# A change to a kernel

A Trainium2 kernel in raw Bass. Each change is traced through the code before it is run; then its result is given, and at the end why.

## The inputs

From the reference program:

~~~python
D_MODEL = 1024
BATCH = 1
SEQ = 512
DEPTH = 2
CHUNK = 64
HGRN_BLOCK = 16
SB_BLOCK = 128
N_EVEN = (DEPTH + 1) // 2
N_ODD = DEPTH // 2
A_HEADS = 4
A_DK = 128
A_DV = 128
A_QK = A_HEADS * A_DK
A_V = A_HEADS * A_DV
B_HEADS = 4
B_HD = 128
B_WIDTH = B_HEADS * B_HD
P_EVEN = 2 * A_QK + 2 * A_V + 3 * B_WIDTH
MIX_EVEN = A_V + B_WIDTH
C_HEADS = 8
C_DQK = 64
C_DV = 128
C_QK = C_HEADS * C_DQK
C_V = C_HEADS * C_DV
C_CONV = 4
P_ODD = 2 * C_QK + 2 * C_V + 2 * C_HEADS
FFN_DIM = 2816
FFN_CONV = 3
EPS = 1e-6
DEPTH_2 = 1
HEAD_DIM = 64
N_HEADS = D_MODEL // HEAD_DIM
N_HEADS_A = N_HEADS // 2
N_HEADS_B = N_HEADS - N_HEADS_A
DILATED_CONFIGS = ((128, 1), (512, 4), (2048, 16))
BLOCK = 128
KV_RANK = D_MODEL // 8
IDX_HEADS = 8
IDX_DIM = 64
IDX_SCALE = (IDX_HEADS * IDX_DIM) ** -0.5
TOPK_MAX = 256
D_FF = -(-8 * D_MODEL // (3 * 256)) * 256
D_IN = sum(SPLITS)
_drawn_inputs = setup_inputs
def setup_inputs(seed=0):
    out = dict(first_inputs(seed))
    for name, value in second_inputs(seed + 1).items():
        if name != "x":
            out[name + "_2"] = value
    return out
def setup_inputs(seed=0):
    import zlib
    import numpy as np
    out = dict(_drawn_inputs(seed))
    spreads = {}
    factors = {'norm_mix_g': 4.187,
     'norm_ffn_g': 4.337,
     'hgrn_norm_g': 7.382,
     'odd_conv_b': 7.48,
     'odd_norm_g': 8.0,
     'ffn_conv_b': 5.152,
     'b_ada_2': 3.361,
     'g_attn_2': 3.771,
     'kv_norm_g_2': 8.0,
     'g_ffn_2': 8.0,
     'g_final_2': 2.791}
    for name, (base, spread) in spreads.items():
        noise = np.random.default_rng([zlib.crc32(name.encode()), seed]).standard_normal(out[name].shape)
        drawn = base * np.exp(spread * noise) if base else spread * noise
        out[name] = jnp.asarray(drawn.astype(out[name].dtype))
    for name, factor in factors.items():
        out[name] = (out[name] * factor).astype(out[name].dtype)
    return out
~~~

## The kernel

This version passes the check below. Parts that the changes do not touch are left out, as marked.

~~~python
from contextlib import ExitStack
import numpy as np
import concourse.bass as bass
from concourse import mybir
F32 = mybir.dt.float32
F32R = mybir.dt.float32r
U8 = mybir.dt.uint8
ALU = mybir.AluOpType
ACT = mybir.ActivationFunctionType
ds = bass.ds
P = 128
D = 1024
T = 512
KT = D // P
NTB = T // P
FF = 2816
FT = FF // P
EPS = 1e-6
CHUNK = 1024
RAW = 2
SPL = 4
TRI = sum(T - P * i for i in range(NTB))
NEG = -1e30
TAKEN = -3e38
TOPK = min(256, T // 4)
N_HEADS = 16
COLS = [("ada_b", 144), ("norm_mix_g", 16), ("norm_ffn_g", 16), ("hgrn_g", 4),
        ("oconv_w", 32), ("oconv_b", 8), ("onorm_g", 8), ("fconv_w", 132), ("fconv_b", 44),
        ("final_g", 8), ("g_attn", 8), ("kv_g", 1), ("g_ffn", 8), ("g_final", 8), ("eps", 1), ("gate_b", 2)]
COL = {}
NCOL = 0
for _name, _n in COLS:
    COL[_name] = NCOL
    NCOL += _n
PHASES = [("even_in", 28, (9, 9, 5, 5)), ("even_out", 8, (2, 2, 2, 2)), ("ffn0", 44, (11, 11, 11, 11)),
          ("down0", 24, (2, 2, 2, 2)), ("odd_in", 24, (4, 4, 4, 4)), ("odd_out", 8, (2, 2, 2, 2)),
          ("ffn1", 44, (11, 11, 11, 11)), ("down1", 24, (2, 2, 2, 2)), ("idx_in", 6, (2, 2, 1, 1)),
          ("attn_in", 16, (5, 5, 3, 3)), ("attn_out", 8, (2, 2, 2, 2)), ("ffn2", 44, (11, 11, 11, 11)),
          ("down2", 24, (2, 2, 2, 2))]
N0, G0 = {}, {}
NCHUNK = 0
_g = (1, 1, 1, 1)
for _name, _n, _u in PHASES:
    N0[_name], G0[_name] = NCHUNK, _g
    NCHUNK += _n
    _g = tuple(a + b for a, b in zip(_g, _u))
ADA_EARLY = 16
ADA_SLOTS = 4
WARM = (2, 4, 4, 14)
DOWN = (8, 8, 6)
OFF_I = [0, 512, 1024, 896]
OFF_J = [896, 1024, 512, 0]
BANK_I = [(0, 0), (1, 0), (2, 0), (1, 384)]
BANK_J = [(1, 384), (2, 0), (1, 0), (0, 0)]
def slopes():
    s = 2.0 ** (-8.0 * (np.arange(N_HEADS, dtype=np.float32) + 1.0) / N_HEADS)
    return [float(v) for v in s[0::2]], [float(v) for v in s[1::2]]
SLOPE_A, SLOPE_B = slopes()
PAIR_J = [[(1, 384), (2, 0), (1, 0), (0, 0)], [(4, 384), (2, 256), (4, 0), (3, 0)]]
SCORE_ORDER = [(0, 3), (1, 3), (0, 1), (1, 2), (0, 2), (1, 1), (0, 0), (1, 0)]
PIECES = [((0, 0, 0),), ((0, 1, 0), (0, 3, 384)), ((1, 0, 0),), ((1, 1, 0), (1, 3, 384)), ((0, 2, 0), (1, 2, 256))]
IDX_SCALE = 512.0 ** -0.5
# ... lines 63 to 70 stand in the diff
         ("neg", 128), ("zero", 128), ("dist", 512), ("logmult", 512), ("sel", 1024), ("selcol", 64)]
CST = {}
NCONST = 0
for _name, _n in CONST:
    CST[_name] = NCONST
    NCONST += _n
NMASK = 11
def constants():
    p = np.arange(128)[:, None]
    f = np.arange(128)[None, :]
    c = np.zeros((128, NCONST), np.float32)
    c[:, CST["ident"]:][:, :128] = (p == f)
    c[:, CST["ones"]:][:, :128] = 1.0
    c[:, CST["neg_incl"]:][:, :128] = -(p >= f).astype(np.float32)
    c[:, CST["neg_ones"]:][:, :128] = -1.0
    c[:, CST["after"]:][:, :128] = (f > p)
    c[:, CST["neg"]:][:, :128] = NEG
    u = np.arange(512)[None, :]
    dist = p + 384 - u
    c[:, CST["dist"]:][:, :512] = dist
    mult = (dist >= 0) * ((dist <= 128).astype(int) + (dist % 4 == 0) + (dist % 16 == 0))
    c[:, CST["logmult"]:][:, :512] = np.where(mult > 0, np.log(np.maximum(mult, 1)), NEG)
    for h in range(8):
        c[:, CST["selcol"] + 9 * h] = 1.0
        c[h, CST["sel"] + 128 * h:CST["sel"] + 128 * h + 128] = 1.0
        c[32 + h, CST["sel"] + 128 * h:CST["sel"] + 128 * h + 128] = 1.0
    m = np.zeros((128, NMASK, 128), np.float32)
    x = (p ^ f) * (f > p)
    for lv in range(7):
        m[:, lv] = x >= 2 ** lv
    m[:, 7] = p == f
    m[:, 8] = f > p
    m[:, 9] = p >= f
    m[:, 10] = p > f
    return c, m.reshape(128, NMASK * 128).astype(np.uint8)
class Link:
    def __init__(self, eng, sem):
        self.eng, self.sem, self.n = eng, sem, 0
    def __call__(self, ins):
        ins.then_inc(self.sem, 1)
        self.n = self.n + 1
        self.eng.wait_ge(self.sem, self.n)
# ... lines 113 to 115 left out
    def left(self, count, per):
        self.n = self.base + count * per
def build(nc, x_in, wstream, adastream, c_in, cols_in, const_in, mask_in, gatew_in, wuk_in, wuv_in, out):
    with ExitStack() as ctx:
# ... lines 120 to 125 left out
        whi = [sb(f"w_hi{s}", [P, CHUNK], F32R) for s in range(SPL)]
        wlo = [sb(f"w_lo{s}", [P, CHUNK], F32R) for s in range(SPL)]
# ... lines 128 to 141 left out
        G = [ctx.enter_context(nc.psum_tensor(f"gemm{i}", [P, T], F32)) for i in range(4)]
        M = [ctx.enter_context(nc.psum_tensor(f"mix{i}", [P, T], F32)) for i in range(4)]
        normps = M[2]
        rstdps = M[3]
        def const(name, n=128, rows=P):
            return cst[0:rows, CST[name]:CST[name] + n]
# ... lines 148 to 158 left out
        with ExitStack() as r:
# ... lines 160 to 168 left out
            E1 = [QKP[:, TRI * i:TRI * i + TRI] for i in range(3)]
            PP = [work[:].rearrange("p a t -> p (a t)")[:, 0:TRI], PT[:, 12:16, :].rearrange("p a t -> p (a t)")[:, 0:TRI]]
            AO8 = PT[:, 12:14, :].rearrange("p a (b t) -> p (a b) t", b=2)
            AO9 = KK
            SETS = [(G[2], G[3], M[3][:, 0:256]), (M[0], M[1], M[2][:, 0:256]), (G[0], G[1], M[3][:, 256:512]),
# ... lines 174 to 178 left out
            def stick_parts(h):
                return [(slice(512 * b, min(512 * b + 512, TRI)), SETS[h][b][:, 0:512 if b < 2 else 256]) for b in range(3)]
        with ExitStack() as r:
            sb("o_over_h", [P, 2 * KT * T], F32, r)
            NUM = ada_raw[:].rearrange("p s (a t) -> p (s a) t", t=T)
            OE = sb("o_e", [P, 2, TRI], F32, r)
            OW = sb("o_w", [P, 2, TRI], F32, r)
# ... lines 186 to 207 left out
        with ExitStack() as r:
            sb("b_over_h", [P, 2 * KT * T], F32, r)
            T2 = sb("b_t2", [P, 18, T], F32, r)
            VA = sb("b_va", [P, NTB, T], F32, r)
            SC = sb("b_score", [P, TRI], F32, r)
            DL = sb("b_dist", [P, 1024], F32, r)
            BI = sb("b_bias", [P, 4, TRI], F32, r)
            zmem = ada_raw[:].rearrange("p s n -> p (s n)")
            Z = [zmem[:, TRI * i:TRI * i + TRI] for i in range(3)] + [cact[:].rearrange("p m n -> p (m n)")[:, 0:TRI]]
            PS = sb("b_pt", [P, 2, TRI], F32, r)
            VB = work
            SB5 = M + [G[3]]
            rows = sqacc
            wuk = sb("b_wuk", [P, 4, P], F32, r)
            wuv = sb("b_wuv", [P, T], F32, r)
            wi = sb("b_wi", [P, 32], F32, r)
            wirow = PS[0:8, 0, 0:T]
# ... lines 225 to 243 left out
        pe_done = sem("pe_done")
        gfree = [sem(f"gemm_free{i}") for i in range(4)]
# ... lines 246 to 263 left out
        S = {}
        def sig(name):
            if name not in S:
                S[name] = sem(name)
            return S[name]
# ... lines 269 to 274 left out
        def _(sp):
# ... lines 276 to 315 left out
            first = 4 * 45 + 2 * RAW
            with sp.Fori(0, (NCHUNK - first) // 4) as b:
                for u in range(4):
                    weights(4 * b + first + u, u % RAW, True)
            for u in range((NCHUNK - first) % 4):
                weights(first + (NCHUNK - first) // 4 * 4 + u, u % RAW, True)
# ... lines 322 to 326 left out
        def _(pool):
            def split_at(n, it, u, wait):
                s = u % SPL
                pool.wait_ge(raw_loaded[u % RAW], 16 * (4 // RAW) * it + 16 * (u // RAW) + 16)
                if wait:
                    pool.wait_ge(pe_done, n - SPL + 1)
# ... lines 333 to 338 left out
            for u in range(4):
                split_at(u, 0, u, u >= SPL)
# ... lines 341 to 346 left out
        def _(pe):
            def three(out_ap, w_h, w_l, r_h, r_l, first, last):
                pe.matmul(out_ap, w_h, r_h, start=first, stop=False)
                pe.matmul(out_ap, w_h, r_l, start=False, stop=False)
                return pe.matmul(out_ap, w_l, r_h, start=False, stop=last)
            def tile_chunk(n, s, bank, uses):
                pe.wait_ge(w_split, n + 1)
                pe.wait_ge(gfree[bank], uses)
                for k in range(KT):
                    mm = three(G[bank][:], whi[s][:, k * P:(k + 1) * P], wlo[s][:, k * P:(k + 1) * P],
                               Hhi[:, k, :], Hlo[:, k, :], k == 0, k == KT - 1)
                mm.then_inc(pe_done, 1)
            def token_body(n, s0, uses, between=None):
                for u in range(4):
                    if u and between is not None:
                        between(u)
                    s = (s0 + u) % SPL
                    pe.wait_ge(w_split, n + u + 1)
                    for j in range(NTB):
                        if u == 0:
                            pe.wait_ge(gfree[j], uses[j])
# ... lines 368 to 374 left out
                    mm.then_inc(pe_done, 1)
            def first_tiles(phase, fill, count=2, before={}):
                for u in range(count):
                    pe.wait_ge(gfree[u], G0[phase][u])
                for k in range(KT):
# ... lines 380 to 382 left out
                    for u in range(count):
                        if k == 0 and u % 2 == 0:
                            pe.wait_ge(w_split, N0[phase] + u + 2)
                        s = (N0[phase] + u) % SPL
                        mm = three(G[u][:], whi[s][:, k * P:(k + 1) * P], wlo[s][:, k * P:(k + 1) * P],
                                   Hhi[:, k, :], Hlo[:, k, :], k == 0, k == KT - 1)
                        if k == KT - 1:
                            mm.then_inc(pe_done, 1)
            def tiles(phase, bodies, done=0, wide=2):
                if done == 0 and phase in FILL:
                    first_tiles(phase, FILL[phase], wide)
                    for u in range(wide, 4):
                        tile_chunk(N0[phase] + u, (N0[phase] + u) % SPL, u, G0[phase][u])
                    first = 1
                else:
                    first = 0
                if bodies > first:
                    with pe.Fori(first, bodies) as i:
                        for u in range(4):
                            tile_chunk(4 * i + N0[phase] + 4 * done + u, (N0[phase] + u) % SPL, u, i + G0[phase][u] + done)
            def down(phase, p_fill):
                with pe.Fori(0, 2) as i:
                    c = 0
                    for m in range(4):
                        k = 0
                        pe.wait_ge(gfree[m], i + G0[phase][m])
                        for nk in DOWN:
                            pe.wait_ge(w_split, 12 * i + N0[phase] + c + 1)
                            for kk in range(nk):
                                if m == 0:
                                    pe.wait_ge(p_ready, FT * p_fill + k + 1)
                                s = (N0[phase] + c) % SPL
# ... lines 415 to 417 left out
                            mm.then_inc(pe_done, 1)
                            c += 1
            def keep_warm(n):
                for _ in range(n):
                    pe.matmul(M[0][:, 0:256], const("ones"), cst[:, 0:256], start=True, stop=True)
            def partial_sums(c0, tile, first, last):
                for j in range(NTB):
                    mm = pe.matmul(normps[:, c0 + j:c0 + j + 1], tile[:, j * P:(j + 1) * P], const("ones")[:, 0:1],
                                   start=first and j == 0, stop=last, skip_group_check=True)
# ... lines 427 to 440 left out
            def token_rows(ps, c0):
                for j in range(NTB):
                    mm = pe.matmul(ps[:, j * P:(j + 1) * P], rst[:, c0 + j:c0 + j + 1].broadcast_to([P, P]), const("ident"),
                                   start=True, stop=True)
                return mm
            def bcast(ps, count, c0=0):
                pe.wait_ge(rstd_ready, count)
# ... lines 448 to 466 left out
            def stick_z(h):
                if h == 0:
                    for u in (2, 3):
                        pe.wait_ge(gfree[u], G0["even_out"][u])
# ... lines 471 to 475 left out
                for u in range(2):
                    pe.wait_ge(gfree[u], G0["even_in"][u] + (6 + h if h < 2 else 9))
# ... lines 478 to 482 left out
                if h == 2:
                    pe.wait_ge(sig("stick_evict"), 1)
                    pe.wait_ge(gfree[1], G0["even_in"][1] + 9)
# ... lines 486 to 488 left out
            def stick_r(h, tiles_, done):
                pe.wait_ge(sig("stick_p"), h + 1)
                for i in tiles_:
                    w = T - P * i
                    bk = stick_bank(h, i)
                    mm = pe.matmul(bk, const("neg_incl"), PP[h % 2][:, OFF_I[i]:OFF_I[i] + w],
                                   start=False, stop=True, skip_group_check=True)
                    for j in range(i + 1, NTB):
                        wj = T - P * j
                        mm = pe.matmul(bk[:, w - wj:w], const("neg_ones"), PP[h % 2][:, OFF_I[j]:OFF_I[j] + wj],
# ... lines 499 to 501 left out
            def stick_o(h):
                pe.wait_ge(sig("stick_a"), h + 1)
                bk = SETS[h][0]
                for i in range(NTB):
                    w = T - P * i
                    mm = pe.matmul(bk[:, i * P:T], VT[:, 1, i, h * P:(h + 1) * P], E1[h % 3][:, OFF_I[i]:OFF_I[i] + w],
# ... lines 508 to 553 left out
            def scan_squares(h):
# ... lines 555 to 557 left out
                for j in range(NTB):
                    mm = pe.matmul(M[1][:, 4 * h + j:4 * h + j + 1], sqt[:, h % 2, j * P:(j + 1) * P], const("ones")[:, 0:1], start=True, stop=True)
# ... lines 560 to 567 left out
            def head_chunk(c):
                n = N0["even_in"] + 20 + c
                tile_chunk(n, n % SPL, c % 2, G0["even_in"][c % 2] + 5 + c // 2)
            tiles("even_in", 2, wide=4)
            token_body(N0["even_in"] + 8, N0["even_in"] + 8, [g + 2 for g in G0["even_in"]],
                       between=lambda u: level(u - 2) if u >= 2 else None)
            for c in range(12, 16):
                tile_chunk(N0["even_in"] + c, c % SPL, c % 4, G0["even_in"][c % 4] + 3)
                level(c - 10)
            token_body(N0["even_in"] + 16, N0["even_in"] + 16, [g + 4 for g in G0["even_in"]],
# ... lines 578 to 620 left out
            for k in range(KT):
                w = slice(GW * k, GW * k + GW)
                mm = three(M[2][0:GW, :], gw_hi[:, w], gw_lo[:, w], Hhi[:, k, :], Hlo[:, k, :], k == 0, k == KT - 1)
            mm.then_inc(sig("gate_mm"), 1)
            with pe.Fori(0, 2) as i:
                token_body(4 * i + N0["odd_in"] + 8, N0["odd_in"] + 8, [i + g + 2 for g in G0["odd_in"]])
            pe.wait_ge(sig("gate_scans"), 1)
            for j in range(NTB):
                mm = pe.transpose(M[0][:, 8 * j:8 * j + 8], GA[:, j * P:(j + 1) * P], const("ident")[0:8, 0:8])
            mm.then_inc(sig("gate_cols"), 1)
            def output_gate(c):
                n = N0["odd_in"] + 16 + c
# ... lines 633 to 635 left out
                for k in range(KT):
                    mm = three(M[3][:], whi[n % SPL][:, k * P:(k + 1) * P], wlo[n % SPL][:, k * P:(k + 1) * P],
                               Hhi[:, k, :], Hlo[:, k, :], k == 0, k == KT - 1)
                mm.then_inc(pe_done, 1)
# ... lines 640 to 643 left out
            def mscores(h):
                rows = slice(64 * (h % 2), 64 * (h % 2) + 64)
                if h == 0:
                    for u in range(4):
                        pe.wait_ge(gfree[u], G0["odd_out"][u])
# ... lines 649 to 651 left out
                for i in range(NTB):
                    b, o = BANK_I[i]
                    mm = pe.matmul(G[b][:, o:o + T - P * i], QK[rows, 4 + h // 2, i * P:(i + 1) * P], QK[rows, h // 2, i * P:T],
# ... lines 655 to 677 left out
            for j in range(NTB):
                mm = pe.transpose(M[2][:, 8 * j:8 * j + 8], GE[:, j * P:(j + 1) * P], const("ident")[0:8, 0:8])
# ... lines 680 to 693 left out
            def turn_sums():
                pe.wait_ge(sig("mabs"), 2)
                for j in range(NTB):
                    mm = pe.transpose(M[0][:, PAIR * j:PAIR * j + PAIR], GROWS[:, j * P:(j + 1) * P], const("ident")[0:PAIR, 0:PAIR])
                mm.then_inc(sig("msum_cols"), 1)
            def turn_inverses():
                pe.wait_ge(sig("minv_cols"), 1)
                for j in range(NTB):
                    mm = pe.transpose(M[0][0:8, j * P:(j + 1) * P], rms[:, 8 * j:8 * j + 8], const("ident"))
# ... lines 703 to 708 left out
                    minv_spread(h)
            pe.wait_ge(sig("gate_am"), 1)
            for h in range(8):
                if h + 1 < 8:
                    mmaxima(h + 1)
                output_gate(h)
                if h + 1 < 8:
                    mscores(h + 1)
                else:
                    minv_spread(0)
                    minv_spread(1)
                mvalues(h)
                if h == 7:
                    minv_spread(2)
                    minv_spread(3)
                if h == 0:
                    pe.wait_ge(sig("msums_zero"), 1)
                else:
                    pe.wait_ge(sig("msq"), h)
                pe.wait_ge(sig("mwsum"), h + 1)
                if h == EARLY_HEADS + 1:
                    pe.wait_ge(sig("mabs"), 1)
                if h >= 1:
                    msquares(h - 1)
                mdenominator(h)
            minv_spread(4)
            pe.wait_ge(sig("mnum"), 8)
            first_tiles("odd_out", FILL["odd_out"], count=WIDE_OUT,
                        before={1: last_squares, 2: turn_sums, 3: turn_inverses, 4: last_spreads})
            for u in range(WIDE_OUT, 4):
                tile_chunk(N0["odd_out"] + u, (N0["odd_out"] + u) % SPL, u, G0["odd_out"][u])
            for u in range(4):
                tile_chunk(4 + N0["odd_out"] + u, (N0["odd_out"] + u) % SPL, u, 1 + G0["odd_out"][u])
            norm(3)
            tiles("ffn1", 11)
            down("down1", 1)
            norm_scale(4)
            bc[0] += 1
            bcast(rstdps, bc[0] + 1, 8)
            keep_warm(WARM[2])
            first_tiles("idx_in", FILL["idx_in"])
            bc[0] += 1
# ... lines 751 to 790 stand in the diff
            for j in range(NTB):
                pe.wait_ge(sig("kb_copied"), j + 1)
                pe.matmul(M[j][:], T2[:, 5, j * P:(j + 1) * P], wuv[:], start=True, stop=True).then_inc(sig("vb_mm"), 1)
            token_body(N0["attn_in"] + 8, N0["attn_in"] + 8, [g + 2 for g in G0["attn_in"]])
            def scores(p):
                if p == 0:
                    pe.wait_ge(sig("vb_copied"), 4)
                    pe.wait_ge(gfree[3], G0["attn_out"][3])
                else:
                    if p == 4:
                        pe.wait_ge(gfree[1], G0["attn_out"][1])
                    pe.wait_ge(sig("att_z"), 2 * p)
                q0, k0 = (10, 14) if p < 4 else (6, 0)
                for a, j in SCORE_ORDER:
                    rows = slice(64 * a, 64 * a + 64)
                    b, o = PAIR_J[a][j]
                    if (a, j) == (1, 1):
                        pe.wait_ge(sig("att_half"), p + 1)
                    mm = pe.matmul(SB5[b][:, o:o + P * (j + 1)], T2[rows, q0 + p % 4, j * P:(j + 1) * P],
                                   T2[rows, k0 + p % 4, 0:P * (j + 1)], start=True, stop=True)
                    if (a, j) == (0, 1):
                        mm.then_inc(sig("att_half"), 1)
                    if j == 0:
                        mm.then_inc(sig(f"att_s{a}"), 1)
            def slot(p, c):
                n = 6 * p + c
                if n < 2:
                    pe.wait_ge(gfree[n], G0["attn_out"][n])
                else:
                    pe.wait_ge(sig("att_c"), n - 1)
            def turn(p, pieces):
                for c in pieces:
                    pe.wait_ge(sig("att_e"), 2 * p + (1 if c < 2 else 2))
                    slot(p, c)
                    for a, i, o in PIECES[c]:
                        z = Z[(2 * p + a) % 4]
                        for j in range(i, NTB):
                            mm = pe.transpose(G[c % 2][:, o + P * (j - i):o + P * (j - i) + P],
                                              z[:, OFF_J[j] + i * P:OFF_J[j] + (i + 1) * P], const("ident"))
                    mm.then_inc(sig("att_t"), 1)
            def inverse_rows(p):
                pe.wait_ge(sig("att_r"), p + 1)
                slot(p, 5)
                for j in range(NTB):
                    for a in range(2):
                        q = 8 * (p % 2) + 4 * a + j
                        mm = pe.matmul(G[1][64 * a:64 * a + 64, j * P:(j + 1) * P], rsm[:, q:q + 1].broadcast_to([P, 64]), const("ident"),
# ... lines 838 to 840 left out
            def values(p):
                if p == 0:
                    pe.wait_ge(gfree[2], G0["attn_out"][2])
# ... lines 844 to 855 left out
            for u in range(2):
                tile_chunk(N0["attn_in"] + 12 + u, (N0["attn_in"] + u) % SPL, u, G0["attn_in"][u] + 3)
            scores(1)
            for u in range(2):
                tile_chunk(N0["attn_in"] + 14 + u, (N0["attn_in"] + 2 + u) % SPL, u, G0["attn_in"][u] + 4)
# ... lines 861 to 874 left out
        def _(dve):
# ... lines 876 to 890 left out
            def residual(n, m, bank, gate):
                dve.wait_ge(pe_done, n + 1)
                dve.scalar_tensor_tensor(out=X[:, ds(m, 1), :].rearrange("p a t -> p (a t)"), in0=G[bank][:], scalar=modv[:, ds(gate + m, 1)],
                                         in1=X[:, ds(m, 1), :].rearrange("p a t -> p (a t)"), op0=ALU.mult, op1=ALU.add).then_inc(gfree[bank], 1)
            def add_square(r, m, slot, first):
                dve.wait_ge(sq_ready, m + KT * r + 1)
                if first:
# ... lines 898 to 945 left out
            for bank in range(4):
                dve.memset(rms[:, bank:bank + 1], 0.0).then_inc(gfree[bank], 1)
# ... lines 948 to 988 left out
            def stick_p(h):
# ... lines 990 to 992 left out
                for b, (part, bank) in enumerate(stick_parts(h)):
                    if h == 2 and b == 2:
                        dve.wait_ge(sig("stick_abs"), 1)
                    ins = dve.scalar_tensor_tensor(out=PP[h % 2][:, part], in0=bank, scalar=0.0, in1=E1[h % 3][:, part],
                                                   op0=ALU.max, op1=ALU.add)
                link(ins)
                for i in range(NTB):
                    o = slice(OFF_I[i], OFF_I[i] + P)
                    ins = dve.tensor_tensor(PP[h % 2][:, o], PP[h % 2][:, o], const("after"), ALU.mult)
                ins.then_inc(sig("stick_p"), 1)
            def stick_mask(h):
                dve.wait_ge(sig("stick_exp"), h + 1)
                for i in range(NTB):
                    ins = dve.copy_predicated(E1[h % 3][:, OFF_I[i]:OFF_I[i] + P], masks[:, 9, :], const("zero"))
# ... lines 1007 to 1092 left out
            def normed_x(r, g, bank=rstdps, done=False):
# ... lines 1094 to 1097 left out
                for k in range(KT):
                    dve.scalar_tensor_tensor(out=X[:, k, :], in0=X[:, k, :], scalar=g[:, k:k + 1], in1=bank[:],
                                             op0=ALU.mult, op1=ALU.mult).then_inc(sig("x_normed"), 1)
            def residual_tiles(phase, r, gate):
                dve.wait_ge(mod_added, gate // 4 - 1)
                for m in range(KT):
                    residual(N0[phase] + m, m, m % 4, gate)
# ... lines 1105 to 1115 left out
            def ffn(phase, f, conv, group=None, turn=0, c=None, groups=11):
                def bodies(begin, end, ada):
                    with dve.Fori(begin, end) as i:
                        for jj in range(2):
# ... lines 1120 to 1122 left out
                            if conv is not None:
# ... lines 1124 to 1127 left out
                                dve.scalar_tensor_tensor(out=y[:, 2:T], in0=G[2 * jj][:, 0:T - 2], scalar=cols[:, ds(2 * i + conv + jj, 1)],
                                                         in1=y[:, 2:T], op0=ALU.mult, op1=ALU.add).then_inc(gfree[2 * jj], 1)
                            dve.wait_ge(z_ready, 2 * i + FT * f + jj + 1)
                            dve.wait_ge(pe_done, 4 * i + N0[phase] + 2 * jj + 2)
                            dve.tensor_tensor(work[:, 2 + jj, :], y, G[2 * jj + 1][:], ALU.mult).then_inc(gfree[2 * jj + 1], 1)
# ... lines 1133 to 1141 left out
            def down(phase, r, gate, group=None, turn=0, gain=False):
# ... lines 1143 to 1146 left out
                for i in range(2):
                    for m in range(4):
                        residual(12 * i + N0[phase] + 3 * m + 2, 4 * i + m, m, gate)
# ... lines 1150 to 1166 left out
            with dve.Fori(0, 2) as i:
                link.inside(i, 8)
                for u in range(4):
                    y = QK[:, ds(4 * i + u, 1), :].rearrange("p a t -> p (a t)")
                    dve.wait_ge(sig("oy"), 4 * i + u + 1)
                    for tap in range(3):
# ... lines 1173 to 1177 left out
                        else:
                            ins.then_inc(gfree[u], 1)
# ... lines 1180 to 1192 left out
            def pair_rows(pair, rows):
                link(dve.memset(pair[:].bitcast(F32), 0.0))
                link(dve.tensor_copy(pair[0:8, :], rows))
                return dve.tensor_tensor(pair[32:PAIR, :], rows, pair[0:8, :].bitcast(F32), ALU.subtract)
# ... lines 1197 to 1208 left out
            def mweights(h):
# ... lines 1210 to 1220 left out
                for i in range(NTB):
                    ins = dve.copy_predicated(w[:, OFF_I[i]:OFF_I[i] + P], masks[:, 10, :], const("zero"))
# ... lines 1223 to 1235 left out
            def pair_copy(pair, rows, n):
                link(dve.tensor_copy(pair[0:n, :], rows))
                dve.tensor_tensor(pair[32:32 + n, :], rows, pair[0:n, :].bitcast(F32), ALU.subtract).then_inc(sig("minv"), 1)
# ... lines 1239 to 1298 left out
            normed_x(4, col("final_g", 0, 8), bank=M[1], done=True)
            dve.wait_ge(small_loaded, 96)
            def seg(j, n=None):
                return slice(OFF_J[j], OFF_J[j] + (P * (j + 1) if n is None else n))
            dve.wait_ge(sig("wi_ready"), 1)
            for h in range(8):
                dve.wait_ge(sig("ix_relu"), h + 1)
                if h >= 1:
                    dve.wait_ge(sig("ix_add"), h)
                for j in range(NTB):
                    w = wi[:, 8 * j + h:8 * j + h + 1]
                    if h == 0:
                        ins = dve.tensor_scalar(SC[:, seg(j)], Z[h % 2][:, seg(j)], w, None, ALU.mult)
                    else:
                        ins = dve.scalar_tensor_tensor(out=SC[:, seg(j)], in0=Z[h % 2][:, seg(j)], scalar=w, in1=SC[:, seg(j)],
                                                       op0=ALU.mult, op1=ALU.add)
                ins.then_inc(sig("ix_add"), 1)
            dve.wait_ge(sig("ix_add"), 8)
            rms_n[0] += 1
            ready(inverse_rms(4, rms_n[0]))
            for j in range(NTB):
                o = OFF_J[j] + P * j
                ins = dve.copy_predicated(SC[:, o:o + P], masks[:, 8, :], const("neg"))
# ... lines 1322 to 1333 left out
            largest(EARLY_ROUNDS)
            spread()
            link(dve.tensor_tensor(T2[:, 5, :], T2[:, 5, :], rstdps[:], ALU.mult))
            dve.tensor_scalar(T2[:, 5, :], T2[:, 5, :], col("kv_g"), None, ALU.mult).then_inc(sig("ckv_n"), 1)
            largest(TOPK // 8 - EARLY_ROUNDS)
# ... lines 1339 to 1351 left out
            def logits(g):
# ... lines 1353 to 1357 left out
                for j in range(NTB):
                    b, o = PAIR_J[g % 2][j]
                    bi = BI[:, g % 4, 384 - P * j:T] if g < 8 else BI[:, g % 4, seg(j)]
                    ins = dve.tensor_tensor_reduce(Z[g % 4][:, seg(j)], SB5[b][:, o:o + P * (j + 1)], bi, 1.0, TAKEN, ALU.add, ALU.max,
# ... lines 1362 to 1369 left out
            def normalised(p):
# ... lines 1371 to 1373 left out
                dve.tensor_tensor(sqt[:, p % 2, :], G[2][:], rows[:], ALU.mult).then_inc(sig("att_y"), 1)
# ... lines 1375 to 1405 left out
        def _(act):
# ... lines 1407 to 1411 left out
            def norm(r, fill, shift, table=None):
                nrm[0] += 1
                act.wait_ge(norm_sum, nrm[0])
                act.activation(rms[:, 0:4], normps[:, 0:4], ACT.Sqrt, bias=col("eps"), scale=1.0 / D).then_inc(rms_ready, 1)
# ... lines 1416 to 1440 left out
            act.activation(rms[:, 0:4], normps[:, 0:4], ACT.Sqrt, bias=col("eps"), scale=1.0 / D).then_inc(rms_ready, 1)
            for k in range(KT):
# ... lines 1443 to 1446 left out
                link(act.activation(work[:, k % 4, :], XN[:, k, :], ACT.Identity, scale=acol[:, k:k + 1], bias=modv[:, k:k + 1]))
                act.activation(Hhi[:, k, :], work[:, k % 4, :], ACT.Copy).then_inc(hhi_ready, 1)
            act.wait_ge(c_loaded[1], 16)
            act.activation(cact[:, 1, :], cact[:, 1, :], ACT.Silu).then_inc(cact_ready, 1)
            def empty(c, tile, scale=1.0):
                act.wait_ge(pe_done, N0["even_in"] + c + 1)
                act.activation(PT[:, tile, :], G[c % 4][:], ACT.Copy, scale=scale).then_inc(gfree[c % 4], 1)
            for c in range(8):
                empty(c, 8 + c)
            for u in range(4):
                act.wait_ge(gfree[u], G0["even_in"][u] + 2)
            act.activation(KK[:], PT[:, 12:16, :], ACT.Sigmoid, scale=-1.0)
            act.activation(PT[:, 12:16, :], PT[:, 12:16, :], ACT.Sigmoid).then_inc(sig("gates_ready"), 1)
            act.wait_ge(sig("gates_ready"), 1)
            act.activation(rms[:, 30:31], cols[:, 0:1], ACT.Copy).then_inc(sig("lvl_qk"), 1)
            act.activation(KP, KK[:], ACT.Copy).then_inc(sig("kp_init"), 1)
            def tokens(i, c):
                act.wait_ge(pe_done, N0["even_in"] + c)
                for j in range(4):
                    act.activation(VT[:, i, j, :], G[j][:], ACT.Copy).then_inc(gfree[j], 1)
            def head_tile(c):
                act.wait_ge(pe_done, N0["even_in"] + 20 + c + 1)
                act.activation(PT[:, c // 2 + 4 * (c % 2), :], G[c % 2][:], ACT.Copy, scale=1.0 if c % 2 else float(P) ** -0.5).then_inc(gfree[c % 2], 1)
            def stick_soft(h):
# ... lines 1471 to 1473 left out
                for b in (2, 0, 1):
                    part, bank = stick_parts(h)[b]
                    ins = act.activation(E1[h % 3][:, part], bank, ACT.Abs)
# ... lines 1477 to 1479 left out
                link(act.activation(E1[h % 3], E1[h % 3], ACT.Exp, scale=-1.0))
                act.activation(E1[h % 3], E1[h % 3], ACT.Ln, bias=1.0).then_inc(sig("stick_l"), 1)
            def stick_weights(h):
                act.wait_ge(sig("stick_r"), h + 1)
                for b, (part, bank) in enumerate(stick_parts(h)):
                    if h >= 2 and b == 2:
                        act.wait_ge(sig("stick_rest"), 1)
                    ins = act.activation(E1[h % 3][:, part], bank, ACT.Exp)
                ins.then_inc(sig("stick_exp"), 1)
            def between_blocks(L):
# ... lines 1490 to 1492 left out
                for h in range(4):
                    act.wait_ge(sig("lvl_mm"), (18 if L == 8 else 22) + h + 1)
                    if L == 8:
                        act.activation(AO8[:, h, :], M[h][:, 0:256], ACT.Copy).then_inc(sig("lvl_copied"), 1)
                    else:
                        act.activation(AO9[:, h, :], M[h][:], ACT.Copy).then_inc(sig("lvl_copied"), 1)
            def scan_copy(h):
# ... lines 1500 to 1503 left out
                act.activation(PT[:, 8 + h, :], M[h % 3][:], ACT.Copy).then_inc(sig("hgrn_copied"), 1)
# ... lines 1505 to 1507 left out
            for u in range(4):
                act.wait_ge(gfree[u], G0["even_in"][u] + 4)
# ... lines 1510 to 1524 left out
            act.activation(rms[:, 0:16], M[1][:, 0:16], ACT.Sqrt, bias=col("eps"), scale=1.0 / P).then_inc(sig("hgrn_rms"), 1)
# ... lines 1526 to 1530 left out
            act.activation(PT[:, 0, :], SETS[0][0][:], ACT.Copy).then_inc(sig("stick_evict"), 1)
# ... lines 1532 to 1534 left out
            def stick_high(k, src):
                act.activation(Hhi[:, k, :], src, ACT.Copy).then_inc(hhi_ready, 1)
# ... lines 1537 to 1554 left out
            def squares(r, phase, gain=None):
                act.preload_act_table(ACT.Sqrt)
                with act.Fori(0, 2) as i:
                    for u in range(4):
                        act.wait_ge(gfree[u], i + G0[phase][u] + 1)
                        act.wait_ge(sq_added, 4 * i + KT * r + u - 1)
                        square(4 * i + u, u % 2)
                        if gain is not None:
                            act.wait_ge(gsq_added, 4 * i + u + 1)
                            act.activation(work[:, u % 2, :], X[:, ds(4 * i + u, 1), :].rearrange("p a t -> p (a t)"), ACT.Square,
                                           scale=cols[:, ds(4 * i + gain + u, 1)]).then_inc(gsq_ready, 1)
            squares(1, "even_out")
            norm(1, 2, 24, ACT.Gelu_apprx_tanh)
            def ffn(phase, f, taps, bias):
                with act.Fori(0, 11) as i:
                    for jj in range(2):
                        y = work[:, jj, :]
                        j = 2 * i + jj
                        act.wait_ge(pe_done, 4 * i + N0[phase] + 2 * jj + 1)
                        act.wait_ge(gfree[2 * jj + 1], i + G0[phase][2 * jj + 1])
                        if taps is not None:
                            act.activation(y, G[2 * jj][:], ACT.Identity, bias=cols[:, ds(j + bias, 1)],
                                           scale=cols[:, ds(j + taps + 2 * FT, 1)]).then_inc(y_ready, 1)
                            act.wait_ge(gfree[2 * jj], i + G0[phase][2 * jj] + 1)
                            act.activation(y, y, ACT.Gelu_apprx_tanh).then_inc(z_ready, 1)
                        else:
                            act.activation(y, G[2 * jj][:], ACT.Silu).then_inc(z_ready, 1)
                            act.wait_ge(z_ready, j + FT * f + 1)
                            act.activation(rms[:, 30 + jj:31 + jj], y[:, 0:1], ACT.Copy).then_inc(gfree[2 * jj], 1)
                        act.wait_ge(gfree[2 * jj + 1], i + G0[phase][2 * jj + 1] + 1)
                        act.activation(Phi[:, ds(j, 1), :].rearrange("p a t -> p (a t)"), work[:, 2 + jj, :], ACT.Copy).then_inc(phi_ready, 1)
            ffn("ffn0", 0, COL["fconv_w"], COL["fconv_b"])
            squares(2, "down0")
            act.wait_ge(pe_done, N0["odd_in"])
# ... lines 1589 to 1592 left out
            with act.Fori(0, 2) as i:
                for u in range(4):
                    c = 4 * i + u
                    y = QK[:, ds(c, 1), :].rearrange("p a t -> p (a t)")
                    act.wait_ge(pe_done, c + N0["odd_in"] + 1)
                    act.activation(y, G[u][:], ACT.Identity, bias=cols[:, ds(c + COL["oconv_b"], 1)],
                                   scale=cols[:, ds(c + COL["oconv_w"] + 24, 1)]).then_inc(sig("oy"), 1)
            for u in range(4):
                act.wait_ge(gfree[u], G0["odd_in"][u] + 2)
# ... lines 1602 to 1605 left out
            act.activation(GF[:], M[2][32:40, :], ACT.Copy).then_inc(sig("gate_copied"), 1)
# ... lines 1607 to 1609 left out
            link(act.activation(GE[:], GE[:], ACT.Exp, scale=-1.0))
            act.activation(GE[:], GE[:], ACT.Ln, bias=1.0).then_inc(sig("gate_soft"), 1)
            act.wait_ge(sig("gate_m"), 1)
            act.activation(GE[:], GE[:], ACT.Exp, scale=-1.0).then_inc(sig("gate_scans"), 1)
            with act.Fori(0, 2) as i:
                act.wait_ge(pe_done, 4 * i + N0["odd_in"] + 12)
                for j in range(4):
                    act.activation(OV[:, j, ds(512 * i, 512)], G[j][:], ACT.Copy).then_inc(gfree[j], 1)
# ... lines 1618 to 1620 left out
            def numerators(h):
# ... lines 1622 to 1625 left out
                act.activation(NUM[:, h, :], G[3][:], ACT.Copy).then_inc(sig("mnum"), 1)
            def gate_out(c):
                act.wait_ge(pe_done, N0["odd_in"] + 16 + c + 1)
                act.activation(OG[:, c, :], M[3][:], ACT.Sigmoid).then_inc(sig("og_out"), 1)
            def early_sums():
                act.wait_ge(sig("mss"), EARLY_HEADS)
                act.wait_ge(sig("mden"), EARLY_HEADS + 1)
                act.activation(GA[:], M[0][0:8, :], ACT.Copy)
# ... lines 1634 to 1638 left out
            def early_roots():
                act.wait_ge(sig("mvar"), 1)
                act.activation(GA[0:EARLY_HEADS, :], GB[0:EARLY_HEADS, :], ACT.Sqrt, scale=1.0 / P).then_inc(sig("mrms"), 1)
            def last_roots():
                act.wait_ge(sig("mvar"), 2)
                act.activation(rst[:], floor[:], ACT.Sqrt, scale=1.0 / P).then_inc(sig("mrms"), 1)
            def head_high(h):
                act.wait_ge(sig("mixo"), h + 1)
                act.activation(Hhi[:, h, :], NUM[:, h, :], ACT.Copy).then_inc(hhi_ready, 1)
            act.wait_ge(sig("floor_cols"), 1)
            act.activation(floor[:], M[2][:, 0:32], ACT.Copy).then_inc(sig("floor_copied"), 1)
# ... lines 1650 to 1653 left out
                if h + 1 < 8:
                    decays(h + 1)
                if h == EARLY_HEADS + 1:
                    early_roots()
                gate_out(h)
                if h == 7:
                    act.preload_act_table(ACT.Sqrt)
                    head_high(0)
                    head_high(1)
                numerators(h)
            head_high(2)
            head_high(3)
            last_sums()
            head_high(4)
            last_roots()
            for h in range(EARLY_HEADS, 8):
                head_high(h)
            squares(3, "odd_out")
            norm(3, 5, 72, ACT.Gelu_apprx_tanh)
            ffn("ffn1", 1, COL["fconv_w"] + 66, COL["fconv_b"] + 22)
            squares(4, "down1", COL["final_g"])
            act.wait_ge(pe_done, N0["idx_in"])
            act.dma_start(DL[:], const_in[:, CST["dist"]:CST["dist"] + 1024]).then_inc(small_loaded, 16)
            act.dma_start(wuk[:], wuk_in).then_inc(small_loaded, 16)
            act.dma_start(wuv[:], wuv_in).then_inc(small_loaded, 16)
            def root():
                nrm[0] += 1
                act.wait_ge(norm_sum, nrm[0])
                act.activation(rms[:, 0:4], normps[:, 0:4], ACT.Sqrt, bias=col("eps"), scale=1.0 / D).then_inc(rms_ready, 1)
            root()
            act.wait_ge(sig("second_mean"), 1)
            act.activation(rms[:, 8:12], rst[:, 4:8], ACT.Sqrt, bias=col("eps"), scale=1.0 / D).then_inc(rms_ready, 1)
            high_tiles(96)
            for c in range(6):
                act.wait_ge(pe_done, N0["idx_in"] + c + 1)
                if c == 5:
                    link(act.activation(sqt[:, 0, :], G[1][:], ACT.Square))
                if c == 4:
                    act.activation(T2[0:64, 4, :], G[0][0:64, :], ACT.Copy)
                    act.activation(T2[64:128, 4, :], G[0][0:64, :], ACT.Copy)
                    act.activation(wirow, G[0][64:72, :], ACT.Copy, scale=IDX_SCALE).then_inc(gfree[0], 1)
                else:
# ... lines 1696 to 1720 stand in the diff
            for j in range(NTB):
                act.wait_ge(sig("vb_mm"), j + 1)
                act.activation(VB[:, j, :], M[j][:], ACT.Copy).then_inc(sig("vb_copied"), 1)
            act.wait_ge(pe_done, N0["attn_in"] + 12)
            for j in range(4):
                act.activation(VA[:, j, :], G[j][:], ACT.Copy).then_inc(gfree[j], 1)
            def exps(g):
                act.wait_ge(sig("att_m"), g + 1)
                for j in range(NTB):
                    o = slice(OFF_J[j], OFF_J[j] + P * (j + 1))
                    q = 4 * (g % 4) + j
                    ins = act.activation(Z[g % 4][:, o], Z[g % 4][:, o], ACT.Exp, bias=nmx[:, q:q + 1], accum_out=sm[:, q:q + 1])
                ins.then_inc(sig("att_e"), 1)
            def copy_turned(p, pieces):
                if p >= 1 and 0 in pieces:
                    act.wait_ge(sig("att_o0"), p)
                    act.wait_ge(sig("att_o1"), p)
                for c in pieces:
                    act.wait_ge(sig("att_t"), 6 * p + c + 1)
                    if c < 4:
                        dst = PS[:, c // 2, 512 * (c % 2):512 * (c % 2) + 512]
                        ins = act.activation(dst, G[c % 2][:], ACT.Copy)
                    elif c == 4:
                        ins = act.activation(PS[:, :, 1024:TRI], G[0][:].rearrange("p (a t) -> p a t", a=2), ACT.Copy)
                    else:
                        act.wait_ge(sig("att_i0"), p + 1)
                        if p >= 1:
                            act.wait_ge(sig("att_y"), p)
                        ins = act.activation(rows[:], G[1][:], ACT.Copy)
                    ins.then_inc(sig("att_c"), 1)
            def pair_high(k):
                act.wait_ge(sig("att_y"), k + 1)
                act.activation(Hhi[:, k, :], sqt[:, k % 2, :], ACT.Copy).then_inc(hhi_ready, 1)
            exps(0)
            exps(1)
            for u in range(4):
                evict(12 + u, u % 2, 6 + u, 0.125)
            for p in range(8):
                if p + 1 < 8:
                    exps(2 * p + 2)
                copy_turned(p, (0, 1))
                if p + 1 < 8:
# ... lines 1763 to 1787 left out
def prepare(i):
# ... lines 1789 to 1793 left out
    ckv, qi, ki, wi = b[:, 2048:2176], b[:, 2176:2688], b[:, 2688:2752], b[:, 2752:2760]
    heads = [a[:, 128 * h:128 * h + 128] for h in range(4) for a in (qb, kb)]
    chunks = [tile_chunks(np.concatenate([qa, fa], 1)), token_chunks(ia), tile_chunks(ga), token_chunks(vb), tile_chunks(np.concatenate(heads, 1)),
# ... lines 1797 to 1799 left out
              tile_chunks(np.concatenate([qi, ki, wi, np.zeros((D, 56), b.dtype), ckv, b_qa, b_ka], 1)), token_chunks(b_va), tile_chunks(b_qb),
# ... lines 1801 to 1843 left out
~~~

## The check

Each version is built for the chip and then run in the instruction-level simulator with its race detector on. The run must end, and the outputs must be finite and agree with the reference within bounds. A version can fail by a data race, a semaphore race, a deadlock, NaN or inf, wrong values, a read of memory that it has not written, or a refusal by the build. The simulator fills memory that was never written with NaN and refuses most reads of bytes that still belong to an earlier tile.

## Change 1, to the kernel above

~~~diff
--- before.py
+++ after.py
@@ -63,8 +63,9 @@
 GW = 40
 PAIR = 40
 EARLY_HEADS = 5
-EARLY_ROUNDS = 6
+EARLY_ROUNDS = 4
 WIDE_OUT = 3
+ATTN_BANK = (0, 1, 2, 0, 3, 1, 2, 3)
 SPREAD_BANK = (2, 1, 2, 1, 2, 3, 1, 2)
 SPREAD_AFTER = {2: 1, 3: 2, 4: 3, 6: 4, 7: 5}
 CONST = [("ident", 128), ("ones", 128), ("neg_incl", 128), ("neg_ones", 128), ("after", 128),
@@ -751,40 +752,45 @@
             bcast(M[1], bc[0])
             for c in range(2, 6):
                 tile_chunk(N0["idx_in"] + c, (N0["idx_in"] + c) % SPL, c % 4, G0["idx_in"][c % 4] + c // 4)
-            def index_logits(h):
-                rows = slice(64 * (h % 2), 64 * (h % 2) + 64)
-                bk = M if h % 2 else G
-                if h == 0:
-                    for u in range(4):
-                        pe.wait_ge(gfree[u], G0["attn_in"][u])
-                if h == 1:
-                    pe.wait_ge(sig("wi_ready"), 1)
+            def index_logits(g):
+                if g == 0:
                     pe.wait_ge(sig("x_normed"), KT)
-                if h >= 2:
-                    pe.wait_ge(sig("ix_relu"), h - 1)
-                for j in range(NTB):
-                    b, o = BANK_J[j]
-                    mm = pe.matmul(bk[b][:, o:o + P * (j + 1)], T2[rows, h // 2, j * P:(j + 1) * P], T2[rows, 4, 0:P * (j + 1)],
-                                   start=True, stop=True)
+                    pe.wait_ge(gfree[0], G0["attn_in"][0])
+                    pe.wait_ge(gfree[3], G0["attn_in"][3])
+                else:
+                    pe.wait_ge(sig("ix_relu"), 2 * g)
+                for j in (1, 3, 2, 0):
+                    for a in range(2):
+                        rows = slice(64 * a, 64 * a + 64)
+                        b, o = PAIR_J[a][j]
+                        mm = pe.matmul(SB5[b][:, o:o + P * (j + 1)], T2[rows, g, j * P:(j + 1) * P], T2[rows, 4, 0:P * (j + 1)],
+                                       start=True, stop=True)
                 mm.then_inc(sig("ix_mm"), 1)
+            def attn_tile(c):
+                u = ATTN_BANK[c]
+                tile_chunk(N0["attn_in"] + c, (N0["attn_in"] + c) % SPL, u, G0["attn_in"][u] + ATTN_BANK[:c].count(u))
             index_logits(0)
             for j in range(NTB):
-                mm = pe.transpose(M[3][:, 8 * j:8 * j + 8], wirow[:, j * P:(j + 1) * P], const("ident")[0:8, 0:8])
+                mm = pe.transpose(G[2][:, 8 * j:8 * j + 8], wirow[:, j * P:(j + 1) * P], const("ident")[0:8, 0:8])
             mm.then_inc(sig("wi_t"), 1)
-            for h in range(1, 8):
-                index_logits(h)
+            attn_tile(0)
+            index_logits(1)
+            attn_tile(1)
+            index_logits(2)
+            pe.wait_ge(sig("wi_ready"), 1)
+            attn_tile(2)
+            index_logits(3)
+            attn_tile(3)
             pe.wait_ge(sig("ckv_sq"), 1)
             pe.wait_ge(sig("ix_relu"), 8)
             for j in range(NTB):
                 mm = pe.matmul(normps[:, j:j + 1], sqt[:, 0, j * P:(j + 1) * P], const("ones")[:, 0:1], start=True, stop=True)
             mm.then_inc(norm_sum, 1)
-            def attn_tiles(first):
-                for u in range(4):
-                    tile_chunk(N0["attn_in"] + first + u, (N0["attn_in"] + u) % SPL, u, G0["attn_in"][u] + first // 4)
-            attn_tiles(0)
+            attn_tile(4)
             bc[0] += 1
             bcast(rstdps, bc[0])
-            attn_tiles(4)
+            for c in range(5, 8):
+                attn_tile(c)
             pe.wait_ge(sig("ckv_n"), 1)
             for u in range(4):
                 pe.matmul(M[u][:], wuk[:, u, :], T2[:, 5, :], start=True, stop=True).then_inc(sig("kb_mm"), 1)
@@ -1696,25 +1702,25 @@
                     act.activation(T2[:, c, :], G[c % 4][:], ACT.Copy).then_inc(gfree[c % 4], 1)
             act.activation(rms[:, 30:31], cols[:, 0:1], ACT.Copy).then_inc(sig("ckv_sq"), 1)
             act.wait_ge(sig("wi_t"), 1)
-            act.activation(wi[:], M[3][:, 0:32], ACT.Copy).then_inc(sig("wi_ready"), 1)
-            for h in range(8):
-                bk = M if h % 2 else G
-                act.wait_ge(sig("ix_mm"), h + 1)
-                if h >= 2:
-                    act.wait_ge(sig("ix_add"), h - 1)
-                act.activation(Z[h % 2][:, 0:512], bk[0][:], ACT.Relu)
-                act.activation(Z[h % 2][:, 512:1024], bk[1][:], ACT.Relu)
-                act.activation(Z[h % 2][:, 1024:TRI], bk[2][:, 0:256], ACT.Relu).then_inc(sig("ix_relu"), 1)
+            act.activation(wi[:], G[2][:, 0:32], ACT.Copy).then_inc(sig("wi_ready"), 1)
+            def evict(chunk, bank, tile, scale=1.0):
+                act.wait_ge(pe_done, N0["attn_in"] + chunk + 1)
+                act.activation(T2[:, tile, :], G[bank][:], ACT.Copy, scale=scale).then_inc(gfree[bank], 1)
+            for g in range(4):
+                act.wait_ge(sig("ix_mm"), g + 1)
+                for a in range(2):
+                    h = 2 * g + a
+                    if h >= 2:
+                        act.wait_ge(sig("ix_add"), h - 1)
+                    act.activation(Z[a][:, 0:512], SB5[3 * a][:], ACT.Relu)
+                    act.activation(Z[a][:, 512:1024], SB5[1 + 3 * a][:], ACT.Relu)
+                    act.activation(Z[a][:, 1024:TRI], M[2][:, 256 * a:256 * a + 256], ACT.Relu).then_inc(sig("ix_relu"), 1)
+                evict(g, ATTN_BANK[g], 10 + g, 0.125)
             nrm[0] += 1
             act.wait_ge(norm_sum, nrm[0])
             act.activation(rms[:, 0:4], normps[:, 0:4], ACT.Sqrt, bias=col("eps"), scale=1.0 / P).then_inc(rms_ready, 1)
-            def evict(chunk, bank, tile, scale=1.0):
-                act.wait_ge(pe_done, N0["attn_in"] + chunk + 1)
-                act.activation(T2[:, tile, :], G[bank][:], ACT.Copy, scale=scale).then_inc(gfree[bank], 1)
             for u in range(4):
-                evict(u, u, 10 + u, 0.125)
-            for u in range(4):
-                evict(4 + u, u, 14 + u)
+                evict(4 + u, ATTN_BANK[4 + u], 14 + u)
             for u in range(4):
                 act.wait_ge(sig("kb_mm"), u + 1)
                 act.activation(T2[:, u, :], M[u][:], ACT.Copy).then_inc(sig("kb_copied"), 1)
~~~

### Trace

1. The hunks.
- Hunk 1: `EARLY_ROUNDS` goes from 6 to 4. New `ATTN_BANK = (0, 1, 2, 0, 3, 1, 2, 3)`.
- Hunk 2 (PE): `index_logits` does two heads per call, in row halves, into `SB5` = M0..M3 and G[3] through `PAIR_J`. The `wirow` transposes move from M[3] to G[2]. `attn_tile(c)` is interleaved and uses bank `ATTN_BANK[c]`. The waits on `gfree`, `x_normed`, `wi_ready` and `ix_relu` change.
- Hunk 3 (ACT): `wi` is read from G[2]. The relus read `SB5` into `Z[a]`. `evict(g, ...)` moves into the loop and writes T2 tiles 10..13. The later evictions use `ATTN_BANK`.

2. `EARLY_ROUNDS`. `largest(4)` plus `largest(TOPK // 8 - 4)` = 4 + 12 = 16 rounds, the same total as 6 + 10. The body of `largest` is left out.

3. Layout. For a=0, `PAIR_J` gives j0 = M1[384:512], j1 = M2[0:256], j2 = M1[0:384], j3 = M0[0:512]. For a=1 it gives j0 = G3[384:512], j1 = M2[256:512], j2 = G3[0:384], j3 = M3[0:512]. ACT copies `SB5[3a]` (M0 or M3) to Z[0:512], `SB5[1+3a]` (M1 or G3) to Z[512:1024], and the half of M2 to Z[1024:1280]. With `OFF_J = [896, 1024, 512, 0]` every segment matches. Head h = 2g+a reads `T2[rows a, g]`, the old `h // 2` and `h % 2`. Each matmul has `start=True, stop=True`, so a shared bank loses written-bits only, never data.

4. The `gfree` counts. idx_in uses banks (2,2,1,1), so `G0["attn_in"]` is reached after the ACT evictions c=4 (G0), c=5 (G1), c=2 (G2) and c=3 (G3). The waits of `attn_tile` for c=0..7 are bank0+0, bank1+0, bank2+0, bank0+1, bank3+0, bank1+1, bank2+1, bank3+1. Each bank is used twice, so `token_body` with `g + 2` and the phase totals (5,5,3,3) still hold. The evictions run in the same order with the same banks, and each waits `pe_done >= N0 + c + 1`.

5. Inputs of `index_logits(0)`. The old code waited on all four `gfree`; the new waits on 0 and 3. The matmuls read T2 tiles 0..3 and 4. `gfree[0]` at `G0["attn_in"][0]` comes from the `wirow` copy at c=4, which follows the copies of tiles 0..4 on ACT's queue; the Trainium skill, PSUM — Partial Sum Buffer, states that this queue is strict FIFO and that an attached increment fires on completion. The old code rested the two halves of tile 4 on that same increment or a later one. Tile 5 (`gfree[1]`) is not read here. G[3] is covered by `gfree[3]`. M1, read by DVE in `normed_x(4, ..., bank=M[1])`, is covered by `x_normed >= KT`. M2 (`normps`) and M3 (`rstdps`) were last read before the H tiles that `first_tiles("idx_in")` consumed; those lines are partly left out.

6. G[2] for the transposes. Is the eviction of idx chunk 2 finished, now that the wait on `gfree[2]` is gone? That eviction precedes c=3 and c=4 on ACT, and PE has waited for both `gfree[3]` and `gfree[0]`. The order runs through ACT's FIFO. `attn_tile(2)` overwrites G[2] only after `pe.wait_ge(sig("wi_ready"), 1)`, which is incremented by the copy into `wi`.

7. Reuse across groups. `index_logits(g)` waits `ix_relu >= 2g`, the last relu of group g-1, so M0..M3 and G3 have been read. ACT waits `ix_mm >= g+1` before any relu, and that increment sits on the last of the eight matmuls. `Z[a]` is rewritten after `ix_add >= h-1`, that is after DVE has finished head h-2, and DVE still reads `Z[h % 2]`. `attn_tile(4)` writes G[3] with a `gfree[3]` wait already met; `pe.wait_ge(sig("ix_relu"), 8)` stands before it and closes the overwrite. The same wait guards the `normps` matmuls into M2 and the `bcast` into M3.

8. Deadlock. PE: logits(0), transposes, tile 0, wait `ix_relu` 2, and so on. ACT: `wi_t`, `ix_mm` 1, relus, evict(0) needing tile 0, which PE has issued without any ACT dependence beyond idx evictions. Group 1 needs `ix_add >= 1`, which needs `wi_ready` and `ix_relu` 1, both earlier on ACT. Tile 3 needs `gfree[0]+1` from evict(0). Tile 5 needs evict(1); tile 6 evict(2); tile 7 needs evict(4), which comes after the `norm_sum` wait, and `norm_sum` is incremented before tile 4. `bcast` needs DVE's `inverse_rms`, needing `rms_ready` from ACT before evict(4). No cycle forms. The weight slot `(N0 + c) % SPL` equals the old `(N0 + u) % SPL`.

9. T2 tiles 10..13 are now written earlier, during the logits. The logits read tiles 0..4, DVE uses tile 5, and `Z`, `SC` and `wi` are separate buffers. No printed reader of those tiles overlaps.

10. Row tiles and bank M2. The matmuls with a=0 read partitions 0..63 and those with a=1 read 64..127, so they are different row tiles. The order `for j in (1, 3, 2, 0): for a in range(2)` issues first (j=1, a=0) into M2[0:256] and immediately next (j=1, a=1) into M2[256:512]. Both write all 128 partitions of one bank, so all four quadrants. Is anything between them? No wait stands in the loop. The Trainium skill, TensorE: Matmul & The Clock Gate, states that matmuls on distinct row groups run concurrently, starting a few nanoseconds apart. The Trainium skill, PSUM — Partial Sum Buffer, states that different row tiles must not access one bank at once, that software must synchronise them, and that such writes raise the collision error at four or more columns. These are 256 columns each.

11. The same layout in `scores(p)` carries a guard: `mm.then_inc(sig("att_half"), 1)` on `(0, 1)` and `pe.wait_ge(sig("att_half"), p + 1)` before `(1, 1)`, exactly the two writes into M2. The new `index_logits` has no such pair. The old version put odd and even heads into M and G, so two row tiles never shared a bank. The other pairs are clean: j=3 uses M0 and M3, j=2 and j=0 use M1 and G3, each bank with one row tile.

12. Weighing. Counts, layout and waits close, with step 6 resting on ACT's queue order. The unguarded pair of step 10 is present on every schedule, at g=0 first, before any later changed code. It is a PSUM bank conflict between two row tiles in M[2], and the version is forecast to fail there as a data race.

Verdict before the run: it fails with a data race (chance of passing: 14 in 100).

### Result

The version failed with a data race.

~~~text
PsumBankConflict: PSUM bank conflict (core 0): PE WRITE(mix2) and the earlier PE WRITE(mix2) both use PSUM bank 6, partitions 0-31, and nothing orders them: the earlier instruction is PE instruction #5477 and engine PE is only synchronized with PE instructions through #5452. PSUM collision: two Tensor Engine matmuls from different row tiles (stationary operands at SBUF partitions 0 and 64, tiling mode 64x128) write the same PSUM bank quadrant (partitions 0-127 and 0-127) without ordering. The PE array runs different row tiles of one tiling mode concurrently; on trn2 this is NRT error 1004 (PSUM_COLLISION) at 4 or more fp32 columns per matmul and silently wrong sums at 1-2 columns.
Prior Instruction I-4374 :  PE Matmult wait:S[gemm_free3]>=41 out=[dt.float32@mix2_set:[[512, 128], [1, 256]]] in=[dt.float32@b_t2_set+2048:[[9216, 64], [1, 256]], dt.float32@b_t2_set+128:[[9216, 64], [1, 128]]] start_tensor_calc=True stop_tensor_calc=True tile_size=(64, 128) tile_position=(0, 0) 
Current Instruction I-4375 :  PE Matmult out=[dt.float32@mix2_set+256:[[512, 128], [1, 256]]] in=[dt.float32@b_t2_set+591872:[[9216, 64], [1, 256]], dt.float32@b_t2_set+589952:[[9216, 64], [1, 128]]] start_tensor_calc=True stop_tensor_calc=True tile_size=(64, 128) tile_position=(64, 0) 
~~~

## Trying a fix

Step 10 already found this fault. PE #5477, I-4375 at tile position (64, 0), is the `(j=1, a=1)` write into mix2+256; I-4374 at (0, 0) is `(j=1, a=0)`. PE's synchronization reaches only #5452, so the pair needs the semaphore that step 11 names in `scores`.

~~~diff
--- before.py
+++ after.py
@@ -760,10 +760,13 @@
                 else:
                     pe.wait_ge(sig("ix_relu"), 2 * g)
-                for j in (1, 3, 2, 0):
-                    for a in range(2):
-                        rows = slice(64 * a, 64 * a + 64)
-                        b, o = PAIR_J[a][j]
-                        mm = pe.matmul(SB5[b][:, o:o + P * (j + 1)], T2[rows, g, j * P:(j + 1) * P], T2[rows, 4, 0:P * (j + 1)],
-                                       start=True, stop=True)
+                for a, j in SCORE_ORDER:
+                    rows = slice(64 * a, 64 * a + 64)
+                    b, o = PAIR_J[a][j]
+                    if (a, j) == (1, 1):
+                        pe.wait_ge(sig("ix_half"), g + 1)
+                    mm = pe.matmul(SB5[b][:, o:o + P * (j + 1)], T2[rows, g, j * P:(j + 1) * P], T2[rows, 4, 0:P * (j + 1)],
+                                   start=True, stop=True)
+                    if (a, j) == (0, 1):
+                        mm.then_inc(sig("ix_half"), 1)
                 mm.then_inc(sig("ix_mm"), 1)
             def attn_tile(c):
~~~

Each group increments `ix_half` once on its first M2 write and waits for `g + 1` before the second, so the two row tiles are ordered. Across groups `ix_relu` already orders M2. `SCORE_ORDER` covers the same eight pairs, puts the increment before the wait, and keeps `ix_mm` on the last matmul. The risks are one more semaphore and an earlier-hidden fault at a left-out reader of M or T2; neither looks likely. Chance of passing: 85 in 100.

The patched version passed the check.

The run confirms that the cause is right and that the patch cures it; the patched version was not run on a chip. One number is misplaced: "PE #5477, I-4375" should give #5477 to I-4374, since the message calls #5477 the earlier instruction. The order between the two M2 writes comes from `ix_half`; the patch also replaces the loop's issue order, which the cure did not need. The printed lines show no other place to mend.

## Why change 1 failed

The rule: matmuls from different row tiles of one tiling mode can run concurrently and must not write one bank quadrant unless a wait or an explicit drain orders them; disjoint columns and queue order do not separate them. The message states the first half, and its own pair, on one queue and at disjoint columns, shows the second. The original `index_logits` kept even heads in G and odd heads in M, so none of its banks took both row tiles. The fault is one that a chip would meet: at this width the message gives the collision error, status 1004 (not run on a chip).

The trace in hindsight. Step 10 decided it, and step 11 found the missing counterpart of `att_half`. One slip: step 5, on `index_logits(0)`, says "The matmuls read T2 tiles 0..3 and 4"; g=0 reads tiles 0 and 4 only. Steps 2, 5 and 9 rested on left-out lines: the body of `largest`, the last readers of M2 and M3, and other users of T2's bytes. The patched version keeps `EARLY_ROUNDS`, the `gfree` and `x_normed` waits, the G[2] transposes and the early evictions, so the simulator accepts them together; that settles nothing about the chip. The trace named no second fault, and the run showed none.

To carry over. When a change issues matmuls from different row tiles, such as partition halves 0:64 and 64:128, in one burst, list the PSUM bank and quadrants of every output. Where two row tiles of one tiling mode write one bank quadrant and no existing wait or drain already orders the two writes, put an increment on the first matmul and a wait before the second, or an explicit drain between them, even when the columns are disjoint.
